# A change to a kernel

A Trainium2 kernel in Tile. Each change is traced through the code before it is run; then its result is given, and at the end why.

## The inputs

From the reference program:

~~~python
D_MODEL = 1024
BATCH = 1
SEQ = 512
DEPTH = 1
D_MIX = 2 * D_MODEL
D_ML = D_MIX // 2
N_ML_HEADS = 4
ML_HEAD_DIM = D_ML // N_ML_HEADS
QK_CONV = 4
ML_CHUNK = 128
D_CV = D_MIX - D_ML
CV_KERNEL = 31
N_IN = 2 * D_ML + D_ML + D_ML + 2 * N_ML_HEADS + 2 * D_CV
D_FF = ((8 * D_MODEL // 3 + 127) // 128) * 128
FFN_KERNEL = 3
N_MOD = 6
EPS = 1e-6
kernel_name = "hymba_style_mlstm_conformer_convffn_block"
_drawn_inputs = setup_inputs
def setup_inputs(seed: int = 0) -> dict:
    key = jax.random.key(seed)
    ks = jax.random.split(key, 24)
    def nrm(k, shape, scale):
        return jax.random.normal(k, shape, jnp.float32) * scale
    def gain(k, shape):
        return 1.0 + nrm(k, shape, 0.05)
    Ly = DEPTH
    fbias = jnp.linspace(3.0, 6.0, N_ML_HEADS, dtype=jnp.float32)[None, :] + nrm(ks[9], (Ly, N_ML_HEADS), 0.1)
    return {
        "x": nrm(ks[0], (BATCH, SEQ, D_MODEL), 1.0),
        "c": nrm(ks[1], (BATCH, D_MODEL), 1.0),
        "ada_w": nrm(ks[2], (Ly, D_MODEL, N_MOD * D_MODEL), 0.5 * D_MODEL ** -0.5),
        "ada_b": nrm(ks[3], (Ly, N_MOD * D_MODEL), 0.02),
        "mix_pre_g": gain(ks[4], (Ly, D_MODEL)),
        "mix_post_g": gain(ks[5], (Ly, D_MODEL)),
        "w_in": nrm(ks[6], (Ly, D_MODEL, N_IN), D_MODEL ** -0.5),
        "qk_conv_w": nrm(ks[7], (Ly, QK_CONV, 2 * D_ML), QK_CONV ** -0.5),
        "qk_conv_b": nrm(ks[8], (Ly, 2 * D_ML), 0.02),
        "igate_b": nrm(ks[10], (Ly, N_ML_HEADS), 0.1),
        "fgate_b": fbias,
        "ml_norm_g": gain(ks[11], (Ly, D_ML)),
        "cv_dw_w": nrm(ks[12], (Ly, CV_KERNEL, D_CV), CV_KERNEL ** -0.5),
        "cv_dw_b": nrm(ks[13], (Ly, D_CV), 0.02),
        "cv_ln_g": gain(ks[14], (Ly, D_CV)),
        "cv_ln_b": nrm(ks[15], (Ly, D_CV), 0.02),
        "w_out": nrm(ks[16], (Ly, D_MIX, D_MODEL), D_MIX ** -0.5),
        "ffn_pre_g": gain(ks[17], (Ly, D_MODEL)),
        "ffn_post_g": gain(ks[18], (Ly, D_MODEL)),
        "ffn_up": nrm(ks[19], (Ly, D_MODEL, 2 * D_FF), D_MODEL ** -0.5),
        "ffn_conv_w": nrm(ks[20], (Ly, FFN_KERNEL, 2 * D_FF), FFN_KERNEL ** -0.5),
        "ffn_conv_b": nrm(ks[21], (Ly, 2 * D_FF), 0.02),
        "ffn_down": nrm(ks[22], (Ly, D_FF, D_MODEL), D_FF ** -0.5),
    }
def setup_inputs(seed=0):
    import zlib
    import numpy as np
    out = dict(_drawn_inputs(seed))
    spreads = {}
    factors = {'mix_pre_g': 3.764,
     'mix_post_g': 3.507,
     'qk_conv_b': 64.0,
     'igate_b': 200.0,
     'ml_norm_g': 5.96,
     'cv_dw_b': 6.54,
     'cv_ln_g': 4.35,
     'cv_ln_b': 22.314,
     'ffn_pre_g': 3.004,
     'ffn_post_g': 3.99,
     'ffn_conv_b': 7.391}
    for name, (base, spread) in spreads.items():
        noise = np.random.default_rng([zlib.crc32(name.encode()), seed]).standard_normal(out[name].shape)
        drawn = base * np.exp(spread * noise) if base else spread * noise
        out[name] = __import__('jax').numpy.asarray(drawn.astype(out[name].dtype))
    for name, factor in factors.items():
        out[name] = (out[name] * factor).astype(out[name].dtype)
    return out
~~~

## The kernel

This version passes the check below. Parts that the changes do not touch are left out, as marked.

~~~python
from contextlib import ExitStack, contextmanager
import numpy as np
import concourse.bass as bass
import concourse.tile as tile
from concourse import mybir
from concourse._compat import with_exitstack
from concourse.masks import make_identity
F32 = mybir.dt.float32
F32R = mybir.dt.float32r
BF16 = mybir.dt.bfloat16
AF = mybir.ActivationFunctionType
ALU = mybir.AluOpType
PSUM = bass.MemoryType.PSUM
P = 128
D = 1024
T = 512
KT = D // P
NT = T // P
# ... lines 19 to 23 left out
LATER = 100000
EPS = 1e-6
SLOTS = 36
# ... lines 27 to 45 left out
PAIRS = 3
@with_exitstack
def decoder_layer(ctx, tc, w_glu0, x, c, adaT, vecs, w_glu, w_qko, w_v0, w_vo, w_mq, w_out, w_up, w_down, out):
    nc = tc.nc
    V, S, G, PE = nc.vector, nc.scalar, nc.gpsimd, nc.tensor
    const = ctx.enter_context(tc.tile_pool(name="const", bufs=1))
    slots = ctx.enter_context(tc.tile_pool(name="slots", bufs=SLOTS))
# ... lines 53 to 55 left out
    upool = ctx.enter_context(tc.tile_pool(name="upool", bufs=1))
    dram = ctx.enter_context(tc.tile_pool(name="dram", bufs=1, space=bass.MemoryType.DRAM))
    adas = ctx.enter_context(tc.tile_pool(name="adas", bufs=ADAS))
    small = ctx.enter_context(tc.tile_pool(name="small", bufs=6))
    psum = ctx.enter_context(tc.tile_pool(name="psum", bufs=1, space=PSUM))
    early_pool = tc.tile_pool(name="early", bufs=2)
    early_raws = early_pool.__enter__()
    @contextmanager
    def in_order():
# ... lines 65 to 69 left out
        for ins in traced[a:]:
            if ins.engine in (V.engine, S.engine, G.engine):
                if ins.engine in last:
                    tc.add_manual_dep(ins, last[ins.engine].name, mybir.DependencyInfo(mybir.DependencyClass.NoSync, mybir.DependencyReason.DATA),
                                      reason="program order")
                last[ins.engine] = ins
    def slot(name, dt=F32):
        return slots.tile([P, T], dt, tag="t", name=name)
# ... lines 78 to 82 left out
    def mmbank(name):
        return psum.tile([P, T], F32, tag="mm", bufs=4, name=name)
    def atbank(name):
        return psum.tile([P, T], F32, tag="at", bufs=2, name=name)
# ... lines 87 to 91 left out
    ident = const.tile([P, P], F32, name="ident")
    make_identity(nc, ident)
    ones = const.tile([P, P], F32, name="ones")
    V.memset(ones, 1.0)
    tri = const.tile([P, P], F32, name="tri")
    G.affine_select(out=tri, in_=ones, pattern=[[1, P]], compare_op=ALU.is_ge, fill=0.0, base=0, channel_multiplier=-1)
    cmask = const.tile([P, P], F32, name="cmask")
    V.memset(cmask, 0.0)
    G.affine_select(out=cmask, in_=cmask, pattern=[[1, P]], compare_op=ALU.is_ge, fill=1e30, base=0, channel_multiplier=-1)
    zero = const.tile([P, 1], F32, name="zero")
    V.memset(zero, 0.0)
    mhalf = const.tile([P, NT], F32, name="mhalf")
    V.memset(mhalf, -0.5)
    vec = const.tile([P, NVEC], F32, name="vec")
    cb = const.tile([P, D], F32, name="cb")
    crow = slots.tile([P, T], F32, tag="t", name="crow"), slots.tile([P, T], F32, tag="t", name="crow")
    for hf in range(2):
        nc.sync.dma_start(crow[hf][:1, :], c[hf * T : (hf + 1) * T].rearrange("(a n) -> a n", a=1))
    xn = [[slot(f"xn{tt}_{hf}") for hf in range(2)] for tt in range(NT)]
    def x_load(tts):
        for tt in tts:
# ... lines 113 to 119 left out
    def vcols(name, i, n):
        a = VEC[name][0] + i
        return vec[:, a : a + n]
    first_silu = const.tile([P, 1], F32, name="first_silu")
    S.activation(first_silu, zero, AF.Silu)
    for hf in range(2):
        S.activation(crow[hf][:1, :], crow[hf][:1, :], AF.Silu)
        PE.matmul(cps[:, hf * T : (hf + 1) * T], ones[:1, :], crow[hf][:1, :], start=True, stop=True)
    x_load(range(2, NT))
    mod = const.tile([P, 48], F32, name="mod")
# ... lines 130 to 135 stand in the diff
        else:
            r = adas.tile([P, D], F32, tag="ada", name=f"ada_{i}")
        load = nc.scalar.dma_start(r, adaT[i // 2][:, (i % 2) * D : (i % 2 + 1) * D])
        if load_behind is not None:
            tc.add_manual_dep(load.ins, load_behind.ins.name, mybir.DependencyInfo(mybir.DependencyClass.NoSync, mybir.DependencyReason.DATA),
                              reason="order on ScalarE")
        junk = small.tile([P, D], BF16, tag="junk", bufs=1, name=f"junk_{i}")
        t = V.scalar_tensor_tensor(out=junk, in0=r, scalar=1.0, in1=cb, op0=ALU.mult, op1=ALU.mult, accum_out=mod[:, i : i + 1])
        tc.add_manual_dep(t.ins, behind.ins.name, mybir.DependencyInfo(mybir.DependencyClass.NoSync, mybir.DependencyReason.DATA),
# ... lines 145 to 157 stand in the diff
        r = raws.tile([P, 2048], F32, tag="raw", name=name)
        nc.sync.dma_start(r[:, :n], view)
        return [w_split(r[:, a : min(a + T, n)], f"{name}_{a}", pool, tag, eng) for a in range(0, n, T)]
    def blk(pieces, b):
        hi, lo = pieces[b // 4]
        a = (b % 4) * P
        return hi[:, a : a + P], lo[:, a : a + P]
    def mm3(ps, a, b, start, stop, again=False):
        for i, (l, r) in enumerate(((a[0], b[0]), (a[0], b[1]), (a[1], b[0]))):
            PE.matmul(ps, l, r, start=start and i == 0, stop=stop and i == 2, skip_group_check=again)
    def colsum(acc, n, name, bank=atbank):
        ps = bank(name)
# ... lines 170 to 172 left out
    def bcast(col, n, name, bank=atbank):
        ps = bank(name)
# ... lines 175 to 177 left out
    def rms_part(ps, n, scale, name):
        m = n // P
        t = small.tile([P, NT], F32, tag="rt", name=f"{name}_t")
        V.tensor_scalar(out=t[:, :m], in0=ps[:, :m], scalar1=scale, scalar2=EPS, op0=ALU.mult, op1=ALU.add)
        r = small.tile([P, NT], F32, tag="rr", name=f"{name}_r")
        G.tensor_tensor(out=r[:, :m], in0=t[:, :m], in1=mhalf[:, :m], op=ALU.pow)
# ... lines 184 to 186 left out
    def first_load(k):
# ... lines 188 to 190 left out
        first.append(r)
# ... lines 192 to 195 left out
    xT_ps = [mmbank(f"xT{j}") if j < 4 else atbank(f"xT{j}") for j in range(KT)]
    def x_scale(tt, xs):
        for hf in range(2):
            if hf or tt == NT - 1:
                S.activation(xn[tt][hf], xn[tt][hf], AF.Identity, scale=xs[:, 1:])
            else:
                V.tensor_scalar(out=xn[tt][hf], in0=xn[tt][hf], scalar1=xs[:, 1:], scalar2=None, op0=ALU.mult)
# ... lines 203 to 205 left out
        for _ in range(n):
# ... lines 207 to 210 left out
    xjunks = [slot(f"xjunk{hf}") for hf in range(2)]
    keep_busy(WARM[0])
    for tt in range(NT):
        xsq = small.tile([P, 2], F32, tag="adap", name=f"xsq{tt}")
        V.scalar_tensor_tensor(out=xjunks[1], in0=xn[tt][1], scalar=1.0, in1=xn[tt][1], op0=ALU.mult, op1=ALU.mult, accum_out=xsq[:, 1:])
        S.activation(xjunks[0], xn[tt][0], AF.Square, accum_out=xsq[:, :1])
        xs = small.tile([P, 2], F32, tag="gsk", name=f"xs{tt}")
        if tt == NT - 1:
            V.tensor_scalar(out=xs[:, :1], in0=xsq[:, :1], scalar1=xsq[:, 1:], scalar2=D * EPS, op0=ALU.add, op1=ALU.add)
# ... lines 220 to 222 left out
        if tt < NT - 1:
            V.tensor_scalar(out=xs[:, :1], in0=xsq[:, :1], scalar1=xsq[:, 1:], scalar2=D * EPS, op0=ALU.add, op1=ALU.add)
        G.tensor_tensor(out=xs[:, 1:], in0=xs[:, :1], in1=mhalf[:, :1], op=ALU.pow)
        xss.append(xs)
    x_scale(NT - 1, xss[-1])
    bp1 = const.tile([P, KT], F32, name="bp1")
    G.tensor_scalar(out=bp1, in0=vcols("ada_b", 0, 2 * KT).rearrange("p (j two) -> p j two", two=2)[:, :, 0], scalar1=1.0, scalar2=None,
                    op0=ALU.add)
    g32 = const.tile([P, KT], F32, name="g32")
    G.tensor_scalar(out=g32, in0=vcols("mix_pre_g", 0, KT), scalar1=RD, scalar2=None, op0=ALU.mult)
    xr = [slot(f"xr{j}") for j in range(KT)]
    def x_out(j, eng):
# ... lines 235 to 238 left out
    def u_tiles(name):
        hi = upool.tile([P, KT, T], F32R, tag="uh", name=f"{name}h")
        lo = upool.tile([P, KT, T], F32R, tag="ul", name=f"{name}l")
        return hi, lo, [(hi[:, j, :], lo[:, j, :]) for j in range(KT)]
    _, _, u = u_tiles("u")
    def make_u(j, src, n, gs, sh, rb, hi, lo, name):
        t = slots.tile([P, T], F32, tag="t", name=f"{name}t")[:, :n]
        V.scalar_tensor_tensor(out=t, in0=src, scalar=gs, in1=rb, op0=ALU.mult, op1=ALU.mult)
        S.activation(hi, t, AF.Identity, bias=sh)
        V.scalar_tensor_tensor(out=lo, in0=t, scalar=sh, in1=hi.bitcast(F32), op0=ALU.add, op1=ALU.subtract)
    glu_ps = {}
    G0 = 6
# ... lines 251 to 254 left out
    def part_sum(k, i):
        if i == 0:
            parts[k] = small.tile([P, 2], F32, tag="adap", name=f"adap{k}"), small.tile([P, 2], F32, tag="gsk", name=f"gsk{k}")
        part = parts[k][0]
        junk = small.tile([P, D], BF16, tag="junk", bufs=1, name=f"junk{k}_{i}")
        V.scalar_tensor_tensor(out=junk, in0=first[k][:, i * D : (i + 1) * D], scalar=1.0, in1=cps, op0=ALU.mult, op1=ALU.mult,
                               accum_out=part[:, i : i + 1])
    def part_gains(k):
        part, gsk = parts[k]
        V.tensor_scalar(out=gsk[:, :1], in0=part[:, :1], scalar1=bp1[:, k : k + 1], scalar2=g32[:, k : k + 1], op0=ALU.add, op1=ALU.mult)
        V.tensor_scalar(out=gsk[:, 1:], in0=part[:, 1:], scalar1=vcol("ada_b", 2 * k + 1), scalar2=None, op0=ALU.add)
    parts = {}
    rows0 = {}
    def w_rows(k):
        rows0[k] = adas.tile([P, D], F32, tag="ada", name=f"wglu0_{k}")
        nc.sync.dma_start(rows0[k][:, : G0 * P], w_glu0[k])
    def w_part(k, a, n):
        wk.append(w_split(rows0[k][:, a : a + n], f"wglu0_{k}_{a}"))
    def glu_pass(ps, i, p):
        a, b = ((0, 0), (1, 0), (0, 1))[p]
        PE.matmul(ps, blk(wk, i)[a], u[k][b], start=k == 0 and p == 0, stop=k == KT - 1 and p == 1)
    for k in range(KT):
# ... lines 277 to 286 left out
        hi, lo = u[k]
        if k == 0:
# ... lines 289 to 292 left out
            sc, sh = parts[k][1][:, :1], parts[k][1][:, 1:]
            S.activation(hi, xT_ps[0], AF.Identity, scale=sc, bias=sh)
# ... lines 295 to 297 left out
            V.tensor_scalar(out=xr[0], in0=xT_ps[0], scalar1=sc, scalar2=sh, op0=ALU.mult, op1=ALU.add)
            G.tensor_tensor(out=lo, in0=xr[k], in1=hi.bitcast(F32), op=ALU.subtract)
            w_part(k, T, (G0 - 4) * P)
# ... lines 301 to 314 left out
            for p in range(3):
                for i in range(4, G0):
                    glu_pass(banks0[i], i, p)
        else:
# ... lines 319 to 322 left out
            w_part(k, T, (G0 - 4) * P)
# ... lines 324 to 326 left out
            sc, sh = parts[k][1][:, :1], parts[k][1][:, 1:]
            S.activation(hi, xr[k], AF.Identity, scale=sc, bias=sh)
            S.activation(xr[k], xr[k], AF.Identity, scale=sc, bias=sh)
            (V if k == KT - 1 else G).tensor_tensor(out=lo, in0=xr[k], in1=hi.bitcast(F32), op=ALU.subtract)
            if k < KT - 1:
                for p in range(3):
                    for i, ps in enumerate(banks0):
                        glu_pass(ps, i, p)
            else:
                for i, ps in enumerate(banks0):
                    glu_pass(ps, i, 0)
                for i, ps in enumerate(banks0):
                    glu_pass(ps, i, 2)
                    glu_pass(ps, i, 1)
# ... lines 341 to 346 stand in the diff
        glu_ps[i // 2, i % 2] = ps
    cspool.__exit__(None, None, None)
    early_pool.__exit__(None, None, None)
    vpool = ctx.enter_context(tc.tile_pool(name="vpool", bufs=2))
    cvs = ctx.enter_context(tc.tile_pool(name="cvs", bufs=CVS))
    cvpool.append(ctx.enter_context(tc.tile_pool(name="cvpool", bufs=2, space=PSUM)))
    cvx = [None] * KT
    gts = []
    mixq = {q: dram.tile([P, PAIRS * T], F32, tag=f"mixq{q}", name=f"mixq{q}") for q in range(1, 5)}
# ... lines 356 to 361 stand in the diff
        t = gts[i]
        S.activation(t, glu_ps[i, 1], AF.Tanh, scale=0.5)
        V.scalar_tensor_tensor(out=t, in0=t, scalar=1.0, in1=glu_ps[i, 0], op0=ALU.add, op1=ALU.mult)
        cvx[i] = t
    def proj(ps, pieces, off):
        for k in range(KT):
            mm3(ps, blk(pieces, off + k), u[k], k == 0, k == KT - 1)
    for i in range(G0 // 2):
# ... lines 370 to 377 stand in the diff
            glu_ps[i, half] = ps
        glu_gate(i)
    vs = [None] * H
    gz = const.tile([P, NT, 2 * H], F32, name="gz")
    GB = 2 * H
    def v_tile(h):
# ... lines 384 to 386 left out
    def make_v0():
# ... lines 388 to 394 left out
        banks = [mmbank(f"v0_{tt}") for tt in range(NT)]
        for tt, ps in enumerate(banks):
            ts = slice(tt * P, (tt + 1) * P)
            for k in range(KT):
                mm3(ps[:, :n], (u[k][0][:, ts], u[k][1][:, ts]), wv[k], k == 0, k == KT - 1)
            V.tensor_tensor(out=gz[:, tt, :], in0=ps[:, DH : DH + GB], in1=vcols("gate_b", 0, GB), op=ALU.add)
            S.activation(vs[0][tt][:, :DH], ps[:, :DH], AF.Copy)
    def part_of(two, tt):
        return two[tt // 2][:, (tt % 2) * DH : (tt % 2 + 1) * DH]
    def make_vo(h):
        w = [z for q in range(2) for z in w_load(w_vo[h - 1, q], f"wvo{h}_{q}")]
        v_tile(h)
        gate = [slot(f"so{h}_{i}") for i in range(2)]
        heads[h][3].extend(gate)
        def some(tt, ps, ks):
            ts = slice(tt * P, (tt + 1) * P)
            for k in ks:
                mm3(ps, (u[k][0][:, ts], u[k][1][:, ts]), w[k], k == 0, k == KT - 1, True)
        def values_out(tt, ps):
            S.activation(vs[h][tt][:, :DH], ps[:, :DH], AF.Copy)
            S.activation(part_of(gate, tt), ps[:, DH:], AF.Tanh, scale=0.5)
        for tt in range(NT if h < H - 1 else 2):
            ps = mmbank(f"vo{h}_{tt}")
# ... lines 418 to 420 left out
        if h == H - 1:
            both = [mmbank(f"vo{h}_{tt}") for tt in (2, 3)]
# ... lines 423 to 430 left out
    def conv4(ps, i, name):
        t = slot(f"{name}c")
        w = lambda tap: vcol("qk_conv_w", tap * 16 + i)
        S.activation(t, ps, AF.Identity, bias=vcol("qk_conv_b", i), scale=w(3))
        for d in range(1, 4):
            last_e[0] = V.scalar_tensor_tensor(out=t[:, d:], in0=ps[:, : T - d], scalar=w(3 - d), in1=t[:, d:], op0=ALU.mult, op1=ALU.add)
        S.activation(t, t, AF.Silu)
        return t
    hy = [None] * (2 * KT)
    heads = {}
    def head_load(h):
        pieces = []
        for part in range(2 if h else 3):
            pieces += w_load(w_qko[(2 * h + 1 if h else 0) + part], f"wqko{h}_{part}")
        heads[h] = (pieces, [], [], [])
    def head_proj(h, i):
        pieces, qs, ks, so = heads[h]
        ps = mmbank(f"qko{h}_{i}")
        proj(ps, pieces, i * KT)
        e = 2 * h + i % 2
        if i < 2:
            qs.append(conv4(ps, e, f"q{h}_{i}"))
        elif i < 4:
            ks.append(conv4(ps, 8 + e, f"k{h}_{i}"))
        else:
            t = slot(f"so{h}_{i}")
            S.activation(t, ps, AF.Tanh, scale=0.5)
            so.append(t)
    last_lo = [None]
    last_e = [None]
# ... lines 461 to 492 stand in the diff
        hi, lo = home
        S.activation(hi, src, AF.Copy)
        minus(lo, src, hi.bitcast(F32))
        for n, q in enumerate(which):
            left[p][f"s{q}"] = hi, lo, n * HT
    @contextmanager
    def urgent():
        tc.cur_priority -= LATER
        yield
        tc.cur_priority += LATER
    def attention(h):
        _, qs, ks, so = heads[h]
        for cc in range(NT):
            n = NS[cc]
            sp = atbank(f"s{h}_{cc}")
            for d in range(2):
                PE.matmul(sp[:, :n], ks[d][:, cc * P : (cc + 1) * P], qs[d][:, cc * P :], start=d == 0, stop=d == 1)
            last_e[0] = V.scalar_tensor_tensor(out=E[h][cc], in0=sp[:, :n], scalar=DH**-0.5, in1=E[h][cc], op0=ALU.mult, op1=ALU.mult)
# ... lines 511 to 514 left out
        hn = [slot(f"hn{h}_{i}") for i in range(2)]
        for tt in range(NT):
            o = atbank(f"o{h}_{tt}")
# ... lines 518 to 523 left out
            S.activation(hv, o[:, :DH], AF.Copy)
            S.activation(junk, hv, AF.Square, accum_out=ssq[:, tt : tt + 1])
            if h and tt % 2:
                V.scalar_tensor_tensor(out=hn[tt // 2], in0=so[tt // 2], scalar=1.0, in1=hn[tt // 2], op0=ALU.add, op1=ALU.mult)
# ... lines 528 to 531 left out
        V.tensor_tensor(out=dm, in0=dm, in1=em[:, :, h], op=ALU.max)
        V.reciprocal(rd, dm)
        V.scalar_tensor_tensor(out=ssq, in0=ssq, scalar=1.0 / DH, in1=rd, op0=ALU.mult, op1=ALU.mult)
        V.tensor_tensor(out=ssq, in0=ssq, in1=rd, op=ALU.mult)
        G.tensor_scalar(out=ssq, in0=ssq, scalar1=EPS, scalar2=None, op0=ALU.add)
        last_fac[0] = G.tensor_tensor(out=fac, in0=ssq, in1=mhalf, op=ALU.pow)
        if h == H - 1:
            V.tensor_tensor(out=fac, in0=fac, in1=rd, op=ALU.mult)
        for tt in range(NT):
            hv = hn[tt // 2][:, (tt % 2) * DH : (tt % 2 + 1) * DH]
            if h == H - 1:
                S.activation(hv, hv, AF.Copy, scale=fac[:, tt : tt + 1])
# ... lines 544 to 568 stand in the diff
    fa, fe, fu, fl, fr, lf = (g16(f"g_{i}") for i in ("fa", "fe", "fu", "fl", "fr", "lf"))
    S.activation(fa, fpre, AF.Abs)
    S.activation(fe, fa, AF.Exp, scale=-1.0)
    V.tensor_scalar(out=fu, in0=fe, scalar1=1.0, scalar2=None, op0=ALU.add)
    S.activation(fl, fu, AF.Ln)
    V.reciprocal(fr, fu)
    V.scalar_tensor_tensor(out=fa, in0=fu, scalar=-1.0, in1=fe, op0=ALU.add, op1=ALU.subtract)
    V.tensor_tensor(out=fr, in0=fr, in1=fa, op=ALU.mult)
    V.tensor_tensor(out=fl, in0=fl, in1=fr, op=ALU.subtract)
    V.scalar_tensor_tensor(out=lf, in0=fpre, scalar=0.0, in1=fl, op0=ALU.min, op1=ALU.subtract)
# ... lines 579 to 581 left out
    def head_tiles(name, dt, three=None):
        three = three or [slots.tile([P, T], dt, tag="t", name=f"{name}{i}") for i in range(3)]
# ... lines 584 to 586 left out
    Mhl = const.tile([P, T], F32R, name="Mhl")
    G.memset(Mhl.bitcast(F32), 0.0)
    pick = const.tile([P, H], F32R, name="pick")
    G.memset(pick.bitcast(F32), 0.0)
    for a in (0, LO):
        G.tensor_copy(pick[a : a + H, :], ident[a : a + H, a : a + H])
    def make_E(h):
        mb = atbank(f"Mb{h}")
        PE.matmul(mb, pick[:, h : h + 1].to_broadcast([P, P]), Mhl, start=True, stop=True)
        md = slot(f"Md{h}")
        V.tensor_tensor(out=md.rearrange("p (t m) -> p t m", t=NT), in0=mb.rearrange("p (t m) -> p t m", t=NT),
                        in1=cmask[:, None, :].to_broadcast([P, NT, P]), op=ALU.add)
        E[h] = head_tiles(f"E{h}", F32)
        for cc in range(NT):
            b = ga[:, cc, h : h + 1]
            S.activation(E[h][cc][:, :P], md[:, cc * P : (cc + 1) * P], AF.Exp, bias=b, scale=-1.0)
            if cc < NT - 1:
                S.activation(E[h][cc][:, P:], mb[:, (cc + 1) * P :], AF.Exp, bias=b, scale=-1.0)
# ... lines 605 to 607 left out
    fps = atbank("fcum")
# ... lines 609 to 613 left out
    V.tensor_tensor(out=ga, in0=gz[:, :, :H], in1=Fc, op=ALU.subtract)
    head_proj(0, 2)
    head_proj(0, 3)
    aps = atbank("aT")
    for tt in range(NT):
        PE.transpose(aps[:H, tt * P : (tt + 1) * P], ga[:, tt, :], ident)
    Mr = slot("Mr")[:H, :]
    V.tensor_tensor_scan(out=Mr, data0=aps[:H, :], data1=zero[:H, :].to_broadcast([H, T]), initial=0.0, op0=ALU.max, op1=ALU.max)
    S.activation(Mhl[:H, :], Mr, AF.Copy)
    V.tensor_tensor(out=Mhl[LO : LO + H, :], in0=Mr, in1=Mhl[:H, :].bitcast(F32), op=ALU.subtract)
    head_proj(0, 4)
    mps = atbank("mtok")
    mv = mps[:, : NT * H].rearrange("p (t h) -> p t h", t=NT)
    for tt in range(NT):
        PE.transpose(mv[:, tt, :], Mr[:, tt * P : (tt + 1) * P], ident[:H, :H])
    em = g16("em")
    V.tensor_tensor(out=em, in0=Fc, in1=mv, op=ALU.add)
    S.activation(em, em, AF.Exp, scale=-1.0)
    head_proj(0, 5)
    make_E(0)
    RD = float(D) ** 0.5
# ... lines 635 to 641 stand in the diff
        V.tensor_copy(t[:n, :], ps[:n, :P])
        for i in range(n // KT):
            queue.dma_start(rows_d[a // KT + i].rearrange("(j p) -> j p", p=P), t[i * KT : (i + 1) * KT, :])
    def row(i, make, name, queue=nc.scalar):
        rows = make(name) if make is not cvtile else [make(f"{name}r{hf}") for hf in range(2)]
        for hf, r in enumerate(rows):
            queue.dma_start(r, rows_d[i][hf * T : (hf + 1) * T].partition_broadcast(P))
        return rows
    def gain(i, first, g):
        V.scalar_tensor_tensor(out=gains[:, i * KT : (i + 1) * KT], in0=mod[:, first : first + KT], scalar=RD, in1=vcols(g, 0, KT),
                               op0=ALU.mult, op1=ALU.mult)
    x1_d = [[dram.tile([P, T], F32, tag=f"x1d{tt}_{hf}", name=f"x1d{tt}_{hf}") for hf in range(2)] for tt in range(NT)]
    def cvtile(name):
        return cvs.tile([P, T], F32, tag="cvs", name=name)
    def sq_sum(src, col, name):
        junk = small.tile([P, T], BF16, tag="junks", bufs=1, name=f"{name}junk")
        S.activation(junk, src, AF.Square, accum_out=col)
    last_factor = [None]
    def token_factor(sq, name):
        t = small.tile([P, 1], F32, tag="tt", name=f"{name}t")
        last_factor[0] = V.tensor_scalar(out=t, in0=sq[:, :1], scalar1=sq[:, 1:2], scalar2=D * EPS, op0=ALU.add, op1=ALU.add)
        r = small.tile([P, 1], F32, tag="tr", name=f"{name}r")
        G.tensor_tensor(out=r, in0=t, in1=mhalf[:, :1], op=ALU.pow)
        return r
    def tok(tt):
        return slice(tt * P, (tt + 1) * P)
    sc2 = mod[:, 24:40].rearrange("p (j two) -> p j two", two=2)
    msq = const.tile([P, 2 * NT], F32, name="msq")
    mixa = [mmbank(f"mixa{tt}") for tt in range(NT)]
    def mix_plain(n, banks, w, tts, start=False):
        k = PLAIN[n]
        for tt in tts:
            mm3(banks[tt], (hy[k][0][:, tok(tt)], hy[k][1][:, tok(tt)]), w, start, n == NP - 1, True)
# ... lines 675 to 691 left out
    def right_split(loaded, pool=None, tag="w"):
        r, name = loaded
        return [w_split(r[:, p * T : (p + 1) * T], f"{name}_{p}", pool, tag, G if p < 2 else V) for p in range(PAIRS)]
    def mix_product(which, w, banks, p, start=False):
        hi, lo, off = left[p][which]
        for q, ps in enumerate(banks):
            ts = slice(off + q * P, off + (q + 1) * P)
            mm3(ps, (hi[:, ts], lo[:, ts]), w[p], start and p == 0, p == PAIRS - 1, True)
    last_kept = [None]
    def kept(banks, name):
        out = [cvtile(f"{name}{q}") for q in range(2)]
        last_kept[0] = S.activation(out[0], banks[0], AF.Copy)
# ... lines 704 to 706 left out
    ysum = const.tile([P, T], F32, name="ysum")
    ysq = const.tile([P, T], F32, name="ysq")
    def behind(ins, anchor):
        tc.add_manual_dep(ins.ins, anchor.ins.name, mybir.DependencyInfo(mybir.DependencyClass.NoSync, mybir.DependencyReason.DATA),
                          reason="order on an engine")
    def conv_tile(j, every=CK):
        cp = cvbank(f"cv{j}")
        w = lambda tap: cvw[:, tap * KT + j : tap * KT + j + 1]
        S.activation(cp, cvx[j], AF.Identity, bias=vcol("cv_dw_b", j), scale=w(CK - 1))
        side = None
        for d in range(1, SIDE + 1):
            t = cvs.tile([P, T], F32, tag="cvs", name=f"cs{j}_{d}")
            if d == 1:
                V.memset(t[:, :d], 0.0)
            S.activation(t[:, d:], cvx[j][:, : T - d], AF.Copy, scale=w(CK - 1 - d))
            if side is not None:
                G.tensor_tensor(out=side[:, d:], in0=side[:, d:], in1=t[:, d:], op=ALU.add)
            else:
                side = t
        for n, d in enumerate(range(SIDE + 1, CK)):
            tap = V.scalar_tensor_tensor(out=cp[:, d:], in0=cvx[j][:, : T - d], scalar=w(CK - 1 - d), in1=cp[:, d:], op0=ALU.mult, op1=ALU.add)
            if every < CK and n % every == 0:
                behind(tap, last_e[0])
# ... lines 730 to 732 left out
        S.activation(y, cp, AF.Copy)
        if side is not None:
            G.tensor_tensor(out=y, in0=y, in1=side, op=ALU.add)
        ys[j] = y
        if j:
            mean_of = ys[0] if j == 1 else ysum
            dl = cvtile(f"ydl{j}")
            V.scalar_tensor_tensor(out=dl, in0=mean_of, scalar=-1.0 / j, in1=y, op0=ALU.mult, op1=ALU.add)
            dst = ysq if j == 1 else dl
            S.activation(dst, dl, AF.Square, scale=(j / (j + 1.0)) ** 0.5)
            if j > 1:
                G.tensor_tensor(out=ysq, in0=ysq, in1=dl, op=ALU.add)
            G.tensor_tensor(out=ysum, in0=mean_of, in1=y, op=ALU.add)
    FREE = 5
    tc.cur_priority += LATER
    for j in range(FREE):
        for _ in conv_tile(j):
            pass
    tc.cur_priority -= LATER
# ... lines 752 to 756 left out
    def pace():
        tc.cur_priority += LATER
        next(paced, None)
        tc.cur_priority -= LATER
    def norm_mean():
        tot = cvbank("ytot")
        PE.matmul(tot, ones, ysum, start=True, stop=True)
        dm = cvtile("ydm")
        V.scalar_tensor_tensor(out=dm, in0=tot, scalar=-1.0 / P, in1=ysum, op0=ALU.mult, op1=ALU.add)
        S.activation(dm, dm, AF.Square, scale=KT**-0.5)
        V.tensor_tensor(out=ysq, in0=ysq, in1=dm, op=ALU.add)
        for j in range(KT):
            last_mean[0] = V.scalar_tensor_tensor(out=ys[j], in0=tot, scalar=-1.0 / D, in1=ys[j], op0=ALU.mult, op1=ALU.add)
# ... lines 770 to 772 left out
    def norm_sums():
        yr.append(colsum(ysq, T, "ry_s", cvbank))
    def norm_factor():
        yr.append(rms_part(yr[0], T, 1.0 / D, "ry"))
    def norm_rows():
        yr.append(bcast(yr[1], T, "ry_b", cvbank))
    def norm_scale(a, b):
        for j in range(a, b):
            V.tensor_tensor(out=ys[j], in0=ys[j], in1=yr[2], op=ALU.mult)
    def norm_silu(a, b):
        for j in range(a, b):
            S.activation(ys[j], ys[j], AF.Silu, bias=vcol("cv_ln_b", j), scale=vcol("cv_ln_g", j))
    def norm_split(a, b):
        for j in range(a, b):
            hi, lo = slot(f"yh{j}", F32R), slot(f"yl{j}", F32R)
            S.activation(hi, ys[j], AF.Copy)
            last_yl[0] = V.tensor_tensor(out=lo, in0=ys[j], in1=hi.bitcast(F32), op=ALU.subtract)
            hy[KT + j] = (hi, lo)
# ... lines 791 to 801 stand in the diff
            head_proj(1, 1)
            pace()
            next(steps)
            pace()
            head_proj(1, 2)
            pace()
# ... lines 808 to 837 left out
        next(values)
        if h < H - 2:
            turns = steps
        else:
            for _ in steps:
                pass
# ... lines 844 to 850 stand in the diff
    for i in range(20, 24):
        ada_block(i, last_mean[0])
    ada_done(16, 24)
    gain(0, 16, "mix_post_g")
    tc.cur_priority -= LATER
    wo = {}
# ... lines 857 to 860 left out
    w11 = right_split(right_load(w_mq[0], "m11"))
    w21 = right_split(right_load(w_mq[2], "m21"))
    wt2 = right_split(right_load(mixq[2], "mt2"))
    with in_order():
# ... lines 865 to 867 left out
        wt3 = right_load(mixq[3], "mt3")
# ... lines 869 to 875 left out
        wt4 = right_load(mixq[4], "mt4")
# ... lines 877 to 886 left out
        for t, ps in zip(k1, low):
            V.tensor_tensor(out=ps, in0=ps, in1=t, op=ALU.add)
# ... lines 889 to 908 left out
    spare.append(upool.tile([P, KT, T], F32, tag="ul", name="spare"))
    for _ in steps:
# ... lines 911 to 914 left out
    for n in range(6, NP - 2):
        mix_first(n)
        if n == 6:
            send_rows(0, KT)
    banks = [atbank(f"mixb{tt}") if tt < 2 else cvbank(f"mixb{tt}") for tt in range(NT)]
    mg = [slot(f"mg{tt}") for tt in range(NT)]
    x1 = side_parts("x1_0") + side_parts("x1_1")
    x1 = [x1[2 * tt : 2 * tt + 2] for tt in range(NT)]
    wide1 = vpool.tile([P, 2 * T + 8], F32, tag="vh", name="g1r")
    g1r = row(0, lambda n: [wide1[:, :T], wide1[:, T : 2 * T]], "g1")
    EARLY = 2
    wt1 = right_load(mixq[1], "mt1")
# ... lines 927 to 933 left out
    with in_order():
# ... lines 935 to 939 left out
        for t, ps in zip(ku3, banks):
            V.tensor_tensor(out=t, in0=ps, in1=t, op=ALU.subtract)
        for t, ps in zip(ku2, banks):
            V.tensor_tensor(out=ps, in0=ps, in1=t, op=ALU.subtract)
        we = wo1_split(wo1_load(0, EARLY), 0, EARLY)
        w22 = right_split(right_load(w_mq[3], "m22"), slots, "t")
# ... lines 946 to 950 left out
        for tt, ps in enumerate(mixa):
            V.tensor_tensor(out=mg[tt], in0=ps, in1=g1r[0], op=ALU.mult)
            sq_sum(ps, msq[:, 2 * tt : 2 * tt + 1], f"mixa{tt}")
        for p in range(PAIRS):
            mix_product("s4", w22, banks[:2], p)
        for t, ps in zip(ku3, banks[2:]):
            V.tensor_tensor(out=ps, in0=ps, in1=t, op=ALU.add)
        for n in range(EARLY):
# ... lines 959 to 965 stand in the diff
            for hf in range(2):
                nc.sync.dma_start(x1[tt][hf], x[tok(tt), hf * T : (hf + 1) * T])
    u2h = upool.tile([P, 2, KT, HT], F32R, tag="uh", name="u2h")
    u2l = upool.tile([P, 2, KT, HT], F32R, tag="ul", name="u2l")
    uns = {}
    def chain_sums(tt):
        ps = banks[tt]
        sq_sum(ps, msq[:, 2 * tt + 1 : 2 * tt + 2], f"mixb{tt}")
        un = adas.tile([P, D], F32, tag="ada", name=f"un{tt}")
        uns[tt] = [un[:, :T], un[:, T:]]
        r = token_factor(msq[:, 2 * tt : 2 * tt + 2], f"rm{tt}")
        V.tensor_tensor(out=uns[tt][1], in0=ps, in1=g1r[1], op=ALU.mult)
        return r
    def chain_x(tt, r):
        xsq = small.tile([P, 2], F32, tag="xsq", name=f"xsq{tt}")
# ... lines 981 to 1005 stand in the diff
    def raw_up(i):
        r = raws.tile([P, 2048], F32, tag="raw", name=f"wup{i}")
        nc.sync.dma_start(r, w_up[i])
        up_w[i] = []
        return r
    def up_split(i, r, pool, tag):
        q = len(up_w[i])
        up_w[i].append(w_split(r[:, q * T : (q + 1) * T], f"wup{i}_{q * T}", pool, tag, V))
    NE = 2
    early = []
    def halves(z):
        return z.rearrange("p (h t) -> p h t", h=2)
    def x1_store(tt):
        for hf in range(2):
            nc.sync.dma_start(x1_d[tt][hf], x1[tt][hf])
    def up_half(th, i, only=None, ks=range(KT)):
        for half, ps in enumerate(early[i]):
            if only not in (None, half):
                continue
            for k in ks:
                mm3(ps[:, th * HT : (th + 1) * HT], blk(up_w[i], half * KT + k), (u2h[:, th, k, :], u2l[:, th, k, :]), k == 0, k == KT - 1)
# ... lines 1027 to 1035 stand in the diff
        for tt in range(2):
            mix_last(tt, 0, LAST)
        for _ in range(2):
            up_split(1, raw1, slots, "t")
        r = chain_sums(0)
        r = chain_x(0, r)
        up_split(1, raw1, slots, "t")
        x1_store(0)
        raw2 = raw_up(2)
        chain_u(0, r)
        mix_last(2, 0, 4)
        turn_tile(0, mmbank)
        mix_last(2, 4, LAST)
# ... lines 1049 to 1078 stand in the diff
    up_half(1, 0)
    up_half(1, 1, 0)
    for k in range(KT):
        mm3(halves(early[1][1]), blk(up_w[1], KT + k), (u2h[:, :, k, :], u2l[:, :, k, :]), k == 0, k == KT - 1)
    for _ in range(4):
        up_split(3, raw3, wpool, "w")
    def conv3(ps, i, name):
        t = cvtile(f"{name}c")
        w = lambda tap: vcol("ffn_conv_w", tap * 44 + i)
        S.activation(t, ps, AF.Identity, bias=vcol("ffn_conv_b", i), scale=w(2))
        for d in range(1, 3):
            V.scalar_tensor_tensor(out=t[:, d:], in0=ps[:, : T - d], scalar=w(2 - d), in1=t[:, d:], op0=ALU.mult, op1=ALU.add)
# ... lines 1091 to 1097 left out
    def weight_load(j):
        sums[j] = side(f"b{j}")
        behind(nc.scalar.dma_start(sums[j], w_down[j]), anchor[0])
    def weight_sums(j):
        b11, b12, b21, b22 = (sums[j][:, a : a + T] for a in range(0, 4 * T, T))
        V.tensor_tensor(out=b11, in0=b12, in1=b11, op=ALU.subtract)
        G.tensor_tensor(out=b12, in0=b22, in1=b12, op=ALU.subtract)
        V.tensor_tensor(out=b22, in0=b22, in1=b11, op=ALU.subtract)
        G.tensor_tensor(out=b21, in0=b21, in1=b22, op=ALU.subtract)
    def weight_store(j):
        behind(nc.scalar.dma_start(spill_t[:, j * 4 * T : (j + 1) * 4 * T], sums.pop(j)), anchor[0])
    af, asum = [], []
    anchor = [None]
    def split_f(src, name, wide, home=None):
        if home is not None:
            hi, lo = home
        elif wide:
            hl = vpool.tile([P, 2 * T + 8], F32R, tag="vh", name=name)
            hi, lo = hl[:, :T], hl[:, T : 2 * T]
        else:
            hi, lo = slot(f"{name}h", F32R), slot(f"{name}l", F32R)
        S.activation(hi, src, AF.Copy)
        V.tensor_tensor(out=lo, in0=src, in1=hi.bitcast(F32), op=ALU.subtract)
        return hi, lo
    for i in range(NF):
        if i < NE:
            pa, pg = early[i]
        else:
# ... lines 1126 to 1128 left out
            if i in (4, 8, 12, 16):
                ada_block(38 + i // 2, last_lo[0])
                ada_block(39 + i // 2, last_lo[0])
# ... lines 1132 to 1134 left out
            if i == 20:
                send_rows(3 * KT, KT)
            both = []
            for half in range(2):
                ps = mmbank(f"up{i}_{half}")
                for k in range(KT):
                    mm3(halves(ps), blk(pieces, half * KT + k), (u2h[:, :, k, :], u2l[:, :, k, :]), k == 0, k == KT - 1)
                both.append(ps)
# ... lines 1143 to 1146 left out
        if i % 2 == 0:
            x_, r_, *more = side_parts(f"f{i}") if i >= AT[-1] else [slot(f"f{q}{i}") for q in "xr"]
        cs = slice(i % 2 * HT, (i % 2 + 1) * HT)
        V.tensor_tensor(out=x_[:, cs], in0=a[:, :HT], in1=g[:, :HT], op=ALU.mult)
        V.tensor_tensor(out=r_[:, cs], in0=a[:, HT:], in1=g[:, HT:], op=ALU.mult)
        if i % 2:
            y_, q_ = more or [slot(f"f{q}{i}") for q in "yq"]
            G.tensor_tensor(out=y_[:, :HT], in0=r_[:, :HT], in1=r_[:, HT:], op=ALU.add)
# ... lines 1155 to 1172 left out
    for tt, hf, make in [(2, 1, atbank), (3, 1, atbank), (0, 0, cvbank), (1, 0, cvbank), (0, 1, mmbank), (1, 1, mmbank), (2, 0, mmbank), (3, 0, mmbank)]:
# ... lines 1174 to 1177 left out
    def product(weights, left, th, hf, name, js=range(JP), start=False, by_tile=JP):
# ... lines 1179 to 1195 left out
    def piece(left, q, w, ps, start, stop):
        hi, lo, off = left
# ... lines 1198 to 1203 left out
    def keep(th, hf, name, make=cvtile):
# ... lines 1205 to 1212 left out
    def back(q, a, b, size):
# ... lines 1214 to 1216 left out
        for n in range(0, (b - a) * size, T):
            m = min(T, (b - a) * size - n)
            hi, lo = slot(f"{q}_{a}_{n}h", F32R), slot(f"{q}_{a}_{n}l", F32R)
# ... lines 1220 to 1244 left out
        for hf in range(2):
# ... lines 1246 to 1250 left out
        return V.tensor_tensor(out=res[tt, hf], in0=banks[tt][hf], in1=g2r[hf], op=ALU.mult)
    def finish(tt, r):
        for hf in (1, 0):
# ... lines 1254 to 1259 left out
    for tt in range(0, NT, 2):
        xr[tt, 0], xr[tt, 1], xr[tt + 1, 0], xr[tt + 1, 1] = side_parts(f"xr{tt}")
    for tt in range(2):
        x1_load(tt)
    late = product(t4, a22_left, 1, 0, "p4", range(1, JP), by_tile=JP - 4)
    for tt in range(2, NT):
        x1_load(tt)
    for tt in range(2):
        for hf in range(2):
# ... lines 1269 to 1271 left out
    for tt in range(2, NT):
        square(tt, 1)
        scaled(tt, 1)
    for tt in range(2, NT):
# ... lines 1276 to 1321 left out
def kernel(**inputs):
# ... lines 1323 to 1326 left out
    for name, a in _layout(inputs).items():
        arrays[f"in_{name}"] = a
        args.append(nc.dram_tensor(f"in_{name}", a.shape, mybir.dt.from_np(a.dtype), kind="ExternalInput").ap())
# ... lines 1330 to 1336 left out
~~~

## The check

Each version is built for the chip and then run in the instruction-level simulator with its race detector on. The run must end, and the outputs must be finite and agree with the reference within bounds. A version can fail by a data race, a semaphore race, a deadlock, NaN or inf, wrong values, a read of memory that it has not written, or a refusal by the build. The simulator fills memory that was never written with NaN and refuses most reads of bytes that still belong to an earlier tile. Tile gives a tile its slot at its first write; tiles of one tag take their slots in the order in which the code first writes them, while other ready work may be reordered; a deadlock over slots is found when the kernel is built.

## Change 1, to the kernel above

~~~diff
--- before.py
+++ after.py
@@ -130,6 +130,7 @@
     spare = []
     cvw = const.tile([P, CK * KT], F32, name="cvw")
     ghalf = const.tile([P, KT], F32, name="ghalf")
+    nhalf = const.tile([P, KT], F32, name="nhalf")
     def ada_block(i, behind, load_behind=None):
         if i % 6 < 4 and 24 <= i < 40:
             r = spare[0][:, 2 * (i % 6) : 2 * (i % 6) + 2, :].rearrange("p j t -> p (j t)")
@@ -145,13 +146,14 @@
                           reason="order on VectorE")
     def ada_done(a, b):
         V.tensor_tensor(out=mod[:, a:b], in0=mod[:, a:b], in1=vcols("ada_b", a, b - a), op=ALU.add)
+    last_w = [None]
     def w_split(src, name, pool=None, tag="w", eng=None):
         n = src.shape[1]
         pool = pool or wpool
         hi = pool.tile([P, T], F32R, tag=tag, name=f"{name}h")
         lo = pool.tile([P, T], F32R, tag=tag, name=f"{name}l")
         S.activation(hi[:, :n], src, AF.Copy)
-        (eng or G).tensor_tensor(out=lo[:, :n], in0=src, in1=hi[:, :n].bitcast(F32), op=ALU.subtract)
+        last_w[0] = (eng or G).tensor_tensor(out=lo[:, :n], in0=src, in1=hi[:, :n].bitcast(F32), op=ALU.subtract)
         return hi, lo
     def w_load(view, name, pool=None, tag="w", eng=None):
         n = view.shape[1]
@@ -341,6 +343,7 @@
         if k == 6:
             V.tensor_scalar(out=cvw, in0=vcols("cv_dw_w", 0, CK * KT), scalar1=0.5, scalar2=None, op0=ALU.mult)
             V.tensor_scalar(out=ghalf, in0=vcols("ml_norm_g", 0, KT), scalar1=0.5, scalar2=None, op0=ALU.mult)
+            V.tensor_scalar(out=nhalf, in0=vcols("ml_norm_g", 0, KT), scalar1=-0.5, scalar2=None, op0=ALU.mult)
     S.activation(cb, cps, AF.Copy)
     opening.__exit__(None, None, None)
     for i, ps in enumerate(banks0):
@@ -356,6 +359,11 @@
     def mix_copy(n):
         q, a = ((1, 0), (3, 1), (2, 3), (4, 2))[n]
         nc.sync.dma_start(mixq[q], w_mq[a])
+    def mix_add(q, src):
+        tc.cur_priority += LATER
+        tc.add_manual_dep(G.dma_start(mixq[q], src, accum_op=ALU.add, max_dma_last_dim=2048).ins, last_w[0].ins.name,
+                          mybir.DependencyInfo(mybir.DependencyClass.NoSync, mybir.DependencyReason.DATA), reason="order on an engine")
+        tc.cur_priority -= LATER
     def glu_gate(i):
         if i % 4 == 0:
             gts.extend(side_parts(f"gt{i}"))
@@ -370,8 +378,11 @@
         glu_gate(i)
     for i in range(G0 // 2, KT):
         glu_weights(i)
-        if i < G0 // 2 + 4:
-            mix_copy(i - G0 // 2)
+        if i < G0 // 2 + 2:
+            mix_copy(2 * (i - G0 // 2))
+            mix_copy(2 * (i - G0 // 2) + 1)
+        else:
+            mix_add(*((1, w_mq[1]), (3, w_mq[3]), (2, mixq[1]))[i - G0 // 2 - 2])
         for half in range(2):
             ps = mmbank(f"glu{i}_{half}")
             proj(ps, glu_w[i], half * KT)
@@ -461,32 +472,30 @@
     last_fac = [None]
     HT = T // 2
     left = [{} for _ in range(PAIRS)]
-    halfy = {}
     def minus(out, a, b, eng=G):
         return eng.tensor_tensor(out=out, in0=a, in1=b, op=ALU.subtract)
-    def left_parts(h, e, y):
+    def left_parts(h, t0, t1):
         z = left[h]
-        if e == 0:
-            halfy[h] = y
-            a11 = slot(f"ma{h}", F32R)
-            S.activation(a11[:, :HT], y[:, :HT], AF.Copy)
-            minus(a11[:, HT:], y[:, :HT], a11[:, :HT].bitcast(F32))
-            z["11"] = a11[:, :HT], a11[:, HT:], 0
-            return
-        x = halfy.pop(h)
+        c0, c1 = 2 * h, 2 * h + 1
+        g0, g1, n0 = ghalf[:, c0 : c0 + 1], ghalf[:, c1 : c1 + 1], nhalf[:, c0 : c0 + 1]
+        yx = slot(f"myx{h}")
+        S.activation(yx[:, HT:], t0[:, HT:], AF.Copy, scale=g0)
+        a11 = slot(f"ma{h}", F32R)
+        S.activation(a11[:, :HT], t0[:, :HT], AF.Copy, scale=g0)
+        S.activation(yx[:, :HT], t1[:, HT:], AF.Copy, scale=g1)
         hi, lo = slot(f"mh{h}", F32R), slot(f"ml{h}", F32R)
-        S.activation(hi, y, AF.Copy)
-        minus(lo, y, hi.bitcast(F32))
+        S.activation(hi, t1, AF.Copy, scale=g1)
+        z["14"], z["23"] = a, b = slot(f"ms14_{h}"), slot(f"ms23_{h}")
+        V.scalar_tensor_tensor(out=a11[:, HT:], in0=t0[:, :HT], scalar=g0, in1=a11[:, :HT].bitcast(F32), op0=ALU.mult, op1=ALU.subtract)
+        V.scalar_tensor_tensor(out=a[:, :HT], in0=t0[:, HT:], scalar=g0, in1=yx[:, :HT], op0=ALU.mult, op1=ALU.subtract)
+        V.scalar_tensor_tensor(out=b[:, :HT], in0=t0[:, :HT], scalar=n0, in1=a[:, :HT], op0=ALU.mult, op1=ALU.add)
+        V.scalar_tensor_tensor(out=b[:, HT:], in0=t0[:, :HT], scalar=g0, in1=yx[:, HT:], op0=ALU.mult, op1=ALU.subtract)
+        V.scalar_tensor_tensor(out=a[:, HT:], in0=t1[:, :HT], scalar=g1, in1=b[:, :HT], op0=ALU.mult, op1=ALU.add)
+        last_lo[0] = V.scalar_tensor_tensor(out=lo, in0=t1, scalar=g1, in1=hi.bitcast(F32), op0=ALU.mult, op1=ALU.subtract)
+        z["11"] = a11[:, :HT], a11[:, HT:], 0
         z["12"], z["22"] = (hi, lo, 0), (hi, lo, HT)
-        z["14"], z["23"] = a, b = slot(f"ms14_{h}"), slot(f"ms23_{h}")
-        minus(a[:, :HT], x[:, HT:], y[:, HT:])
-        minus(b[:, :HT], a[:, :HT], x[:, :HT])
-        minus(b[:, HT:], x[:, :HT], x[:, HT:])
-        G.tensor_tensor(out=a[:, HT:], in0=y[:, :HT], in1=b[:, :HT], op=ALU.add)
+        tc.cur_priority += LATER
         sums_split(h, "23", (slot(f"ms23h{h}", F32R), slot(f"ms23l{h}", F32R)))
-    def mix_add(q, src):
-        tc.cur_priority += LATER
-        behind(G.dma_start(mixq[q], src, accum_op=ALU.add, max_dma_last_dim=2048), last_fac[0])
         tc.cur_priority -= LATER
     def sums_split(p, which, home):
         src = left[p].pop(which)
@@ -544,25 +553,26 @@
                 continue
             V.tensor_scalar(out=hv, in0=hv, scalar1=fac[:, tt : tt + 1], scalar2=rd[:, tt : tt + 1], op0=ALU.mult, op1=ALU.mult)
         yield
+        turned_h = []
         for e in range(2):
             tp = atbank(f"hT{h}_{e}")
             for tt in range(NT):
                 src = hn[tt // 2][:, (tt % 2) * DH + e * P : (tt % 2) * DH + (e + 1) * P]
                 PE.transpose(tp[:, tt * P : (tt + 1) * P], src, ident)
-            t = tp if h else so[e]
             if not h:
-                V.scalar_tensor_tensor(out=t, in0=t, scalar=1.0, in1=tp, op0=ALU.add, op1=ALU.mult)
-            g = ghalf[:, 2 * h + e : 2 * h + e + 1]
+                V.scalar_tensor_tensor(out=tp, in0=so[e], scalar=1.0, in1=tp, op0=ALU.add, op1=ALU.mult)
+            turned_h.append(tp)
             if h < PAIRS:
-                y = slot(f"hy{h}_{e}") if h else t
-                S.activation(y, t, AF.Copy, scale=g)
-                left_parts(h, e, y)
+                if e:
+                    left_parts(h, *turned_h)
                 continue
+            t, g = tp, ghalf[:, 2 * h + e : 2 * h + e + 1]
             hi, lo = slot(f"hh{h}_{e}", F32R), slot(f"hl{h}_{e}", F32R)
             S.activation(hi, t, AF.Copy, scale=g)
             last_lo[0] = V.scalar_tensor_tensor(out=lo, in0=t, scalar=g, in1=hi.bitcast(F32), op0=ALU.mult, op1=ALU.subtract)
             hy[2 * h + e] = (hi, lo)
     make_v0()
+    mix_add(4, mixq[2])
     def g16(name):
         return const.tile([P, NT, H], F32, name=name)
     fpre = gz[:, :, H : 2 * H]
@@ -635,7 +645,7 @@
     gains = const.tile([P, 4 * KT], F32, name="gains")
     rows_d = [dram.tile([D], F32, tag=f"row{i}", name=f"row_d{i}") for i in range(4)]
     def send_rows(a, n, queue=nc.scalar):
-        ps = mmbank(f"gT{a}") if a == KT else atbank(f"gT{a}")
+        ps = atbank(f"gT{a}")
         PE.transpose(ps[:n, :P], gains[:, a : a + n], ident)
         t = side(f"gTs{a}") if a == 3 * KT else slot(f"gTs{a}") if a == 0 else vpool.tile([P, 2 * T + 8], F32, tag="vh", name=f"gTs{a}")
         t = t[:, :P]
@@ -791,11 +801,6 @@
     for h in range(H - 1):
         head_load(h + 1)
         steps = attention(h)
-        if h == 1:
-            mix_add(1, w_mq[1])
-            mix_add(3, w_mq[3])
-        if h == 2:
-            mix_add(2, mixq[1])
         if h == 0:
             head_proj(1, 0)
             next(steps)
@@ -844,7 +849,6 @@
         next(values)
         if h == H - 2:
             norm_sums()
-    mix_add(4, mixq[2])
     tc.cur_priority += LATER
     for i in range(16, 20):
         ada_block(i, scaled)
@@ -959,7 +963,6 @@
             mix_plain(n, banks, we[n], (0, 1))
         wo += wo1_split(wo1_load(EARLY + 4, NP), EARLY + 4, NP)
     V.scalar_tensor_tensor(out=gains[:, KT : 2 * KT], in0=sc2[:, :, 0], scalar=1.0, in1=vcols("ffn_pre_g", 0, KT), op0=ALU.add, op1=ALU.mult)
-    V.tensor_copy(gains[:, 2 * KT : 3 * KT], sc2[:, :, 1])
     V.tensor_scalar(out=gains[:, KT : 2 * KT], in0=gains[:, KT : 2 * KT], scalar1=RD, scalar2=None, op0=ALU.mult)
     def x1_in(tts):
         for tt in tts:
@@ -981,25 +984,37 @@
         for hf, m in enumerate((mg[tt], uns[tt][1])):
             V.scalar_tensor_tensor(out=x1[tt][hf], in0=m, scalar=r, in1=x1[tt][hf], op0=ALU.mult, op1=ALU.add)
             sq_sum(x1[tt][hf], xsq[:, hf : hf + 1], f"x1_{tt}_{hf}")
-        for hf, un in enumerate(uns[tt]):
-            V.tensor_tensor(out=un, in0=x1[tt][hf], in1=gs2r[hf], op=ALU.mult)
         return token_factor(xsq, f"rf{tt}")
     def chain_u(tt, r):
         for hf, un in enumerate(uns[tt]):
-            V.scalar_tensor_tensor(out=un, in0=un, scalar=r, in1=sh2r[hf], op0=ALU.mult, op1=ALU.add)
+            V.tensor_scalar(out=un, in0=x1[tt][hf], scalar1=r, scalar2=None, op0=ALU.mult)
     turned = {}
     def turn_tile(tt, bank=atbank):
         turned[tt] = [bank(f"xT{tt}_{hf}") for hf in range(2)]
         for tp, un in zip(turned[tt], uns[tt]):
             for i in range(NT):
                 PE.transpose(tp[:, i * P : (i + 1) * P], un[:, i * P : (i + 1) * P], ident)
-    def turn_out(tt):
-        for hf, tp in enumerate(turned[tt]):
-            js = slice(NT * hf, NT * (hf + 1))
-            part = tp.rearrange("p (j t) -> p j t", j=NT)
-            hi, lo = (z[:, tt // 2, js, (tt % 2) * P : (tt % 2 + 1) * P] for z in (u2h, u2l))
-            S.activation(hi, part, AF.Copy)
-            last_lo[0] = V.tensor_tensor(out=lo, in0=part, in1=hi.bitcast(F32), op=ALU.subtract)
+    zs = {}
+    def turn_z(tt, hf):
+        z = zs[tt, hf] = cvtile(f"z{tt}_{hf}")
+        tp = turned[tt][hf]
+        for i in range(NT):
+            j = NT * hf + i
+            cs, gs, sh = slice(i * P, (i + 1) * P), gains[:, KT + j : KT + j + 1], sc2[:, j, 1:]
+            if hf:
+                V.tensor_scalar(out=z[:, cs], in0=tp[:, cs], scalar1=gs, scalar2=sh, op0=ALU.mult, op1=ALU.add)
+            else:
+                S.activation(z[:, cs], tp[:, cs], AF.Identity, scale=gs, bias=sh)
+    def turn_views(tt, hf):
+        js = slice(NT * hf, NT * (hf + 1))
+        hi, lo = (z[:, tt // 2, js, (tt % 2) * P : (tt % 2 + 1) * P] for z in (u2h, u2l))
+        return zs[tt, hf].rearrange("p (j t) -> p j t", j=NT), hi, lo
+    def turn_hi(tt, hf):
+        z, hi, _ = turn_views(tt, hf)
+        S.activation(hi, z, AF.Copy)
+    def turn_lo(tt, hf):
+        z, hi, lo = turn_views(tt, hf)
+        last_lo[0] = V.tensor_tensor(out=lo, in0=z, in1=hi.bitcast(F32), op=ALU.subtract)
     def mix_last(tt, a, b):
         for n in range(a, b):
             mix_plain(EARLY + n, banks, wo[n], (tt,))
@@ -1027,9 +1042,6 @@
     up_w = {0: w_load(w_up[0], "wup0", slots, "t", V)}
     x1_in(range(1))
     raw1 = raw_up(1)
-    send_rows(KT, 2 * KT, nc.sync)
-    gs2r = row(1, cvtile, "gs2", nc.sync)
-    sh2r = row(2, cvtile, "sh2", nc.sync)
     x1_in(range(1, NT))
     LAST = NP - EARLY
     with in_order():
@@ -1049,30 +1061,50 @@
         r = chain_sums(1)
         r = chain_x(1, r)
         x1_store(1)
-        turn_out(0)
         chain_u(1, r)
+        turn_z(0, 0)
+        turn_z(0, 1)
+        turn_hi(0, 0)
+        turn_lo(0, 0)
         mix_last(3, 0, 4)
         turn_tile(1)
         mix_last(3, 4, LAST)
+        early += [[mmbank(f"up{i}_{half}") for half in range(2)] for i in range(NE)]
         r = chain_sums(2)
+        turn_hi(0, 1)
+        turn_lo(0, 1)
         r = chain_x(2, r)
         x1_store(2)
         raw3 = raw_up(3)
-        turn_out(1)
         chain_u(2, r)
-        early += [[mmbank(f"up{i}_{half}") for half in range(2)] for i in range(NE)]
+        turn_z(1, 0)
+        turn_z(1, 1)
+        turn_hi(1, 0)
+        turn_lo(1, 0)
         up_half(0, 0, 0)
         turn_tile(2)
+        turn_hi(1, 1)
+        turn_lo(1, 1)
+        r = chain_sums(3)
         up_half(0, 0, 1)
+        r = chain_x(3, r)
         up_half(0, 1, 0, range(3))
-        r = chain_sums(3)
-        r = chain_x(3, r)
-        up_split(1, raw1, slots, "t")
         x1_store(3)
         chain_u(3, r)
-        turn_out(2)
+        turn_z(2, 0)
+        turn_z(2, 1)
         turn_tile(3, cvbank)
-        turn_out(3)
+        turn_hi(2, 0)
+        turn_lo(2, 0)
+        turn_hi(2, 1)
+        turn_lo(2, 1)
+        turn_z(3, 0)
+        turn_z(3, 1)
+        turn_hi(3, 0)
+        turn_lo(3, 0)
+        turn_hi(3, 1)
+        turn_lo(3, 1)
+        up_split(1, raw1, slots, "t")
         up_half(0, 1, 0, range(3, KT))
         for _ in range(4):
             up_split(2, raw2, wpool, "w")
~~~

### Trace

1. The diff, in order.
   - `nhalf` is a new const tile [128, 8].
   - `w_split` records its subtract in `last_w`.
   - `nhalf` is written at `k == 6`.
   - `mix_add` is redefined earlier, behind `last_w[0]`, and called at `i` = 5, 6, 7 and after `make_v0`. The copies go two per trip, and the old calls go.
   - `left_parts` takes both PSUM banks and uses slots `myx`, `ma`, `mh`, `ml`, `ms14`, `ms23`. The head loop keeps two `at` banks.
   - `send_rows` always uses `atbank`. The copy into `gains[:, 16:24]`, the `send_rows(KT, 2 * KT)` call and the rows `gs2r`, `sh2r` go.
   - `chain_x` and `chain_u` change. `turn_out` becomes `turn_z`, `turn_hi`, `turn_lo` with `z` tiles of tag `cvs`. The FFN opening is reordered.

2. `mix_add`: are the right sums formed? With `G0 = 6` the loop runs `i` = 3 to 7. Trip 3 copies w0 to mixq1 and w1 to mixq3. Trip 4 copies w3 to mixq2 and w2 to mixq4. Trip 5 adds w1 to mixq1, trip 6 adds w3 to mixq3, and trip 7 adds mixq1 to mixq2, giving w0+w1+w3. After `make_v0`, mixq2 is added to mixq4. These are the sums the old calls formed, in the same sequence. The copies precede the adds in the code, and mixq tiles are dependency-tracked, so each add waits for its copy and for the add it reads. The Trainium skill requires exactly such a completion wait beside an accumulating DMA, and also that accumulation be issued from GpSimd, which `G.dma_start(..., accum_op=ALU.add` does. `last_w[0]` names an instruction already traced by earlier weight splits, so the edge points backward and forms no cycle.

3. `left_parts`: do the values match? Old x is `t0*g0`, old y is `t1*g1`.
   - `a[:, :HT]` = `t0[:, HT:]*g0 - yx[:, :HT]`, and `yx[:, :HT]` is `t1[:, HT:]*g1`: x right minus y right.
   - `b[:, :HT]` = `t0[:, :HT]*n0 + a`: a minus x left, since `nhalf` carries -0.5.
   - `b[:, HT:]` = x left minus `yx[:, HT:]`, which is x right.
   - `a[:, HT:]` = y left plus `b[:, :HT]`.
   All four match the removed lines, and `yx` is filled by ScalarE before those reads.

4. Are the operands legal? Each `scalar_tensor_tensor` there has one PSUM tensor (`t0` or `t1`) and one SBUF tensor. `out=tp, in0=so[e], ... in1=tp` likewise reads PSUM once and writes fp32. GpSimd touches only `ms23` and its hi/lo in `sums_split`, all SBUF slots. No operand breaks the PSUM rules.

5. Could holding both `hT` banks starve tag `at` (2 slots)? Between the first write of `hT{h}_0` and the last read of `hT{h}_1` the generator neither yields nor writes another `at` bank. Slots of tag `t` per head: `myx`, `ma`, `mh`, `ml`, `ms14`, `ms23`, `ms23h`, `ms23l`, eight. Previously h ≥ 1 had nine with two `hy` tiles. Demand did not grow there; at h = 0 the `so` pair ends at the two bank updates.

6. Removed rows: does anything still read `rows_d[1]`, `rows_d[2]` or `gains[:, 16:24]`? Among printed lines only the removed `gs2r`, `sh2r` and `send_rows(KT, 2 * KT)` did. `turn_z` uses `gains[:, KT + j]`, completed by the multiply by `RD`, and `sc2[:, j, 1:]`, the shift the deleted copy took at the same point.

7. Is the normalisation preserved? `chain_u` gives `x1*r`. After the transpose, partition p of column block i in half `hf` is channel (4*hf+i)*128+p, and `turn_z` applies gain and shift of j = 4*hf+i. This is the former formula. `uns[tt][0]` is now first written in `chain_u`, before `turn_tile` reads it. `uns[tt][1]` is read as `m` in `chain_x` and only then overwritten.

8. PSUM in the opening: `xT0` takes two `mm` banks, and `early[0]` can use the other two once `mixa` is evacuated. `early[1]` follows the release of `xT0` after `turn_z(0, *)`. Moving `early +=` is harmless because a slot is given at first write. `turn_tile(3, cvbank)` comes after `chain_sums(3)` finishes with the `mixb` bank.

9. Which parts of `u2h` and `u2l` exist when the up-projections read them? `turn_views(tt, hf)` covers `[:, tt // 2, 4*hf : 4*hf+4, (tt % 2)*128 : (tt % 2 + 1)*128]`. For th = 0:
   - tt=0, hf=0: k 0-3, tokens 0-127, written before `mix_last(3, 0, 4)`.
   - tt=0, hf=1: k 4-7, tokens 0-127, written after `chain_sums(2)`.
   - tt=1, hf=0: k 0-3, tokens 128-255, by `turn_hi(1, 0)` and `turn_lo(1, 0)`.
   - tt=1, hf=1: k 4-7, tokens 128-255, by `turn_hi(1, 1)` and `turn_lo(1, 1)`.

   The new text then runs `turn_lo(1, 0)`, `up_half(0, 0, 0)`, `turn_tile(2)`, `turn_hi(1, 1)`, `turn_lo(1, 1)`.

10. Does `up_half(0, 0, 0)` restrict its k? The signature is `up_half(th, i, only=None, ks=range(KT))`, so the third 0 is `only`, and `ks` is 0 to 7. At k = 0 it reads `u2h[:, 0, 0, :]`, 256 tokens, all written. At k = 3 likewise. At k = 4 it reads `u2h[:, 0, 4, 0:256]`. Tokens 0-127 exist, but 128-255 come only from `turn_hi(1, 1)`, later in the code. k = 5, 6, 7 and `u2l` repeat this.

11. Could dependency tracking repair that? Tracking follows the code's access order. The matmul is recorded before the write, so the later write is ordered after the read, not the reverse. The `in_order` lines add program-order edges and move no write ahead. Nothing else printed writes that block. The tiles sit in tags `uh` and `ul` of `upool` with `bufs=1`: the same memory earlier held `u` (and `spare` for `ul`), so these bytes still belong to an earlier tile. The old text had a whole `turn_out(1)` before `up_half(0, 0, 0)`, covering both halves.

12. Remaining reads: `up_half(0, 0, 1)` and `up_half(0, 1, 0, range(3))` follow `turn_lo(1, 1)`. The th = 1 reads follow `turn_lo(3, 1)`. The moved `up_split(1, ...)` makes the fourth piece, needed only by half 1 of unit 1 later. The `z` tiles peak at about two live in program order, where four row tiles stood before.

13. Weighing: the mixing sums, head algebra and banks hold. The certain fault is the matmul at k = 4 in `up_half(0, 0, 0)`, reading tt=1, hf=1 parts of `u2h`/`u2l` ahead of their write on every schedule. The expected first failure is a refused read of bytes not written under that tile; wrong values would only be the consequence if such a read were let through.

Verdict before the run: it reads memory that it has not written, or goes out of bounds (chance of passing: 3 in 100).

### Result

The version read memory that it had not written, or went out of bounds.

~~~text
RuntimeError: Attempt to read data for sbuf tensor u2h_3848 (id: 677) accessed memory that's potentially conflicting with
  - ms14_3135 (line 863, id: 510)
~~~

## Trying a fix

Steps 9 to 11 found it: `up_half(0, 0, 0)` reads `u2h` (id 677) at k = 4 to 7 before `turn_hi(1, 1)`. The bytes' recorded owner, `ms14_3135` (line 863, id 510), is likely an earlier `uh` tile from a left-out line. The second k half must follow `turn_lo(1, 1)`.

~~~diff
--- before.py
+++ after.py
@@ -1082,8 +1082,9 @@
         turn_hi(1, 0)
         turn_lo(1, 0)
-        up_half(0, 0, 0)
+        up_half(0, 0, 0, range(NT))
         turn_tile(2)
         turn_hi(1, 1)
         turn_lo(1, 1)
+        up_half(0, 0, 0, range(NT, KT))
         r = chain_sums(3)
         up_half(0, 0, 1)
~~~

With `NT = 4`, k 0 to 3 needs only the hf = 0 blocks, already written; k 4 to 7 now follows both hf = 1 writes. The group starts at k = 0 and stops at k = 7 in a bank that `turn_tile(2)` does not use, much as the `range(3)` split already does. No tile is added. The remaining risk is a later race or wrong value which this failure hid. Chance of passing: 88 in 100.

The patched version passed the check.

The run confirms that the reordered reads close the fault and that nothing behind it fails the check; the patched version was not run on a chip. The patch cures the fault. `turn_tile(2)` keeps its place, now between the two k halves of the group. That `ms14_3135` was likely a `uh` tile is a guess at left-out lines.

## Why change 1 failed

The deciding rule is the checker's: most reads of bytes still belonging to an earlier tile are refused, this matmul's among them. Tile orders accesses by the traced code, so a write that stands after the read waits for it, never the reverse.

The kernel before the change called `turn_out(1)`, which wrote both halves, before this `up_half`.

By the code, a chip (not run) would multiply leftover bytes in place of channel blocks 4 to 7 for tokens 128 to 255 in this `up_half`, so it is harmed too.

The trace in hindsight. The forecast was right. Steps 9 and 10 decided it: the four coverage blocks, then the reading of `only` against `ks`, put the first bad read at k = 4. Step 11 showed that dependency tracking cannot move the write forward.

Step 11 named `u` as what the memory "earlier held"; the message names a different tile as the conflicting holder, and its allocation is not printed, so that tile's pool and tag remain unseen.

The patched version keeps the mixing sums, the head algebra and the bank order that steps 2 to 8 closed, and it passed, which supports those closings in the simulator only.

To carry over. When a tile's production is split into halves and interleaved with its consumers, list for each consumer call the exact index block it reads, default arguments included, and check that every block is written earlier in the code.
